# Vector engine's running semaphore count for dependent instructions: helper class replaced by a local list and closure

A Trainium2 kernel in raw Bass, reviewed for correctness before it was run.

## The reference

~~~python
import jax, jax.numpy as jnp
from jax import lax
import numpy as np
D_MODEL = 2048
BATCH = 1
SEQ = 512
DEPTH = 2
N_EVEN = (DEPTH + 1) // 2
N_ODD = DEPTH // 2
W_A = D_MODEL // 2
W_B = D_MODEL // 2
HEAD_DIM = 64
CONV_A = 3
CONV_B = 31
W_C = D_MODEL
POOL_WINDOWS = (2, 4, 8, 16)
N_POOL_GROUPS = len(POOL_WINDOWS)
G_C = W_C // N_POOL_GROUPS
EVEN_IN = 4 * W_A + 3 * W_B
ODD_IN = 2 * W_C
EPS = 1e-6
kernel_name = "hybrid_shortconv_conformer_pool_sandwich"
def _rmsnorm(x, g):
    xf = x.astype(jnp.float32)
    r = lax.rsqrt(jnp.mean(xf * xf, axis=-1, keepdims=True) + EPS)
    return (xf * r).astype(x.dtype) * g
def _layernorm(x, g, b):
    xf = x.astype(jnp.float32)
    mu = jnp.mean(xf, axis=-1, keepdims=True)
    var = jnp.mean(jnp.square(xf - mu), axis=-1, keepdims=True)
    return ((xf - mu) * lax.rsqrt(var + EPS)).astype(x.dtype) * g + b
def _causal_dwconv(x, w):
    k, c = w.shape
    return lax.conv_general_dilated(
        x, w[:, None, :].astype(x.dtype), window_strides=(1,),
        padding=[(k - 1, 0)], dimension_numbers=("NWC", "WIO", "NWC"),
        feature_group_count=c)
def _causal_pool_means(v):
    s = v.shape[1]
    cs = jnp.cumsum(v.astype(jnp.float32), axis=1)
    pos = jnp.arange(1, s + 1, dtype=jnp.int32)
    outs = []
    for win, c in zip(POOL_WINDOWS, jnp.split(cs, N_POOL_GROUPS, axis=-1)):
        shifted = jnp.pad(c, ((0, 0), (win, 0), (0, 0)))[:, :s]
        cnt = jnp.minimum(pos, win).astype(jnp.float32)[None, :, None]
        outs.append((c - shifted) / cnt)
    return jnp.concatenate(outs, axis=-1).astype(v.dtype)
def _even_mixer(h, w_in, a_conv, b_conv, b_conv_bias, b_ln_g, b_ln_b, w_out):
    p = h @ w_in
    a_x, a_b, a_c, a_z, b_val, b_gate, b_z = jnp.split(p, 7, axis=-1)
    ya = a_b * _causal_dwconv(a_c * a_x, a_conv)
    yb = b_val * jax.nn.sigmoid(b_gate)
    yb = _causal_dwconv(yb, b_conv) + b_conv_bias
    yb = jax.nn.silu(_layernorm(yb, b_ln_g, b_ln_b))
    u = jnp.concatenate([ya * jax.nn.silu(a_z), yb * jax.nn.silu(b_z)], axis=-1)
    return u @ w_out
def _odd_mixer(h, w_in, c_w, c_b, c_scale, w_out):
    p = h @ w_in
    v, z = jnp.split(p, 2, axis=-1)
    pooled = _causal_pool_means(v) - v
    bsz, s, _ = v.shape
    g = pooled.reshape(bsz, s, N_POOL_GROUPS, G_C)
    g = jnp.einsum("bsgc,gcd->bsgd", g, c_w) + c_b
    y = g.reshape(bsz, s, W_C) * c_scale
    return (y * jax.nn.silu(z)) @ w_out
def setup_inputs(seed: int = 0) -> dict:
    key = jax.random.key(seed)
    ks = jax.random.split(key, 24)
    f32 = jnp.float32
    def nrm(k, shape, scale):
        return jax.random.normal(k, shape, f32) * scale
    def gain(k, shape):
        return 1.0 + 0.05 * jax.random.normal(k, shape, f32)
    return {
        "x": jax.random.normal(ks[0], (BATCH, SEQ, D_MODEL), f32),
        "e_norm_pre": gain(ks[1], (N_EVEN, D_MODEL)),
        "e_norm_post": gain(ks[2], (N_EVEN, D_MODEL)),
        "e_w_in": nrm(ks[3], (N_EVEN, D_MODEL, EVEN_IN), D_MODEL ** -0.5),
        "e_a_conv": nrm(ks[4], (N_EVEN, CONV_A, W_A), CONV_A ** -0.5),
        "e_b_conv": nrm(ks[5], (N_EVEN, CONV_B, W_B), CONV_B ** -0.5),
        "e_b_conv_bias": nrm(ks[6], (N_EVEN, W_B), 0.02),
        "e_b_ln_g": gain(ks[7], (N_EVEN, W_B)),
        "e_b_ln_b": nrm(ks[8], (N_EVEN, W_B), 0.02),
        "e_w_out": nrm(ks[9], (N_EVEN, W_A + W_B, D_MODEL), (W_A + W_B) ** -0.5),
        "o_norm_pre": gain(ks[10], (N_ODD, D_MODEL)),
        "o_norm_post": gain(ks[11], (N_ODD, D_MODEL)),
        "o_w_in": nrm(ks[12], (N_ODD, D_MODEL, ODD_IN), D_MODEL ** -0.5),
        "o_c_w": nrm(ks[13], (N_ODD, N_POOL_GROUPS, G_C, G_C), G_C ** -0.5),
        "o_c_b": nrm(ks[14], (N_ODD, N_POOL_GROUPS, G_C), 0.02),
        "o_c_scale": gain(ks[15], (N_ODD, W_C)),
        "o_w_out": nrm(ks[16], (N_ODD, W_C, D_MODEL), W_C ** -0.5),
    }
def reference(x, e_norm_pre, e_norm_post, e_w_in, e_a_conv, e_b_conv, e_b_conv_bias,
              e_b_ln_g, e_b_ln_b, e_w_out, o_norm_pre, o_norm_post, o_w_in, o_c_w,
              o_c_b, o_c_scale, o_w_out):
    for layer in range(DEPTH):
        i = layer // 2
        if layer % 2 == 0:
            h = _rmsnorm(x, e_norm_pre[i])
            y = _even_mixer(h, e_w_in[i], e_a_conv[i], e_b_conv[i], e_b_conv_bias[i],
                            e_b_ln_g[i], e_b_ln_b[i], e_w_out[i])
            x = x + _rmsnorm(y, e_norm_post[i])
        else:
            h = _rmsnorm(x, o_norm_pre[i])
            y = _odd_mixer(h, o_w_in[i], o_c_w[i], o_c_b[i], o_c_scale[i], o_w_out[i])
            x = x + _rmsnorm(y, o_norm_post[i])
    return x
_drawn_inputs = setup_inputs
def setup_inputs(seed=0):
    import zlib
    import numpy as np
    out = dict(_drawn_inputs(seed))
    spreads = {}
    factors = {'e_b_conv_bias': 3.101, 'e_b_ln_b': 6.75}
    for name, (base, spread) in spreads.items():
        noise = np.random.default_rng([zlib.crc32(name.encode()), seed]).standard_normal(out[name].shape)
        drawn = base * np.exp(spread * noise) if base else spread * noise
        out[name] = __import__('jax').numpy.asarray(drawn.astype(out[name].dtype))
    for name, factor in factors.items():
        out[name] = (out[name] * factor).astype(out[name].dtype)
    return out
~~~

## The kernel before

This version passed the check below.

~~~python
from contextlib import ExitStack, contextmanager
import numpy as np
import concourse.bass as bass
from concourse import mybir
F32 = mybir.dt.float32
F32R = mybir.dt.float32r
BF16 = mybir.dt.bfloat16
ALU = mybir.AluOpType
ACT = mybir.ActivationFunctionType
AX = mybir.AxisListType
P = 128
D = 2048
T = 512
TT = T // P
KT = D // P
W_A = D // 2
CB = W_A // P
CONV_A, CONV_B = 3, 31
WINDOWS = (2, 4, 8, 16)
NG = len(WINDOWS)
G_C = D // NG
EPS = 1e-6
SLAB = 2048
SLOTS = 4
RAW = 2
LOOKAHEAD = SLOTS - 1
NBLK = D // T
PAD = 32
E1A = CB
E1B = CB // 2
E1C = CB // 4
E1 = E1A + E1B + E1C
E2 = NBLK
O1V = O1Z = KT // 4
O1C = 1
O2 = NBLK
AT_E2 = E1
AT_O1 = AT_E2 + E2
AT_O1C = AT_O1 + O1V + O1Z
AT_O2 = AT_O1C + O1C
STEPS = AT_O2 + O2
LAST = SLOTS * STEPS
A_X, A_B, A_C, A_Z, B_VAL, B_GATE, B_Z = (n * W_A for n in range(7))
PRE0 = 0
MID = TT
POST1 = 3 * TT
SETS = 4 * TT
TILES_SQUARED = [PRE0 + t for t in range(TT)] + [MID + 2 * t + 1 for t in range(TT)]
VECTORS = (("conv_b", CB * CONV_B), ("conv_a", CB * CONV_A), ("bias_b", CB), ("ln_g", CB),
           ("ln_b", CB), ("c_b", KT), ("c_scale", KT))
AT_VEC = {name: sum(n for _, n in VECTORS[:i]) for i, (name, _) in enumerate(VECTORS)}
NVEC = sum(n for _, n in VECTORS)
class Chain:
    def __init__(self, engine, signal):
        self.engine, self.signal, self.count, self.base = engine, signal, 0, 0
    def link(self, ins):
        self.count += 1
        ins.then_inc(self.signal, 1)
        self.engine.wait_ge(self.signal, self.base + self.count)
    @contextmanager
    def loop(self, first, end, links):
        before = self.count
        with self.engine.Fori(first, end) as i:
            self.base = (i - first) * links if first else i * links
            yield i
        assert self.count == before + links
        self.count, self.base = before + links * (end - first), 0
def build(nc, x, vec, e_pre, e_post, e_in, e_out, o_pre, o_post, o_in, o_cw, o_out, out):
    ctx = ExitStack()
    with ctx:
        def sb(name, shape, dt=F32):
            return ctx.enter_context(nc.sbuf_tensor(name, shape, dt))
        def sem(name):
            return ctx.enter_context(nc.semaphore(name))
        h_hi = sb("h_hi", [P, KT, T], F32R)
        h_lo = sb("h_lo", [P, KT, T], F32R)
        rows = sb("rows", [P, KT, T])
        tok = rows[:, :, :].rearrange("p (t a) c -> p t (a c)", t=TT)
        raw = sb("raw", [P, RAW, SLAB])
        w_hi = sb("w_hi", [P, SLOTS, SLAB], F32R)
        w_lo = sb("w_lo", [P, SLOTS, SLAB], F32R)
        scratch = sb("scratch", [P, KT * T])
        shifted = sb("shifted", [P, 3, PAD + T])
        vecs = sb("vecs", [P, NVEC])
        ident = sb("ident", [P, P])
        ones = sb("ones", [P, P])
        inv_count = sb("inv_count", [P, WINDOWS[-1]])
        minus_half = sb("minus_half", [P, 1])
        junk = sb("junk", [P, 2, T], BF16)
        sumsq = sb("sumsq", [P, SETS, NBLK])
        total = sb("total", [P, SETS])
        meansq = sb("meansq", [P, SETS])
        rstd = sb("rstd", [P, SETS])
        gain_pre = scratch[:, 0:D]
        sig, a_c, csum, mean, vsum, ln_rstd, var, sq, sz0, sz1 = (
            scratch[:, D + n * T:D + (n + 1) * T] for n in range(10))
        sz = (sz0, sz1)
        gain_post, gain_next, resid0, resid1 = (scratch[:, n * D:(n + 1) * D] for n in range(4))
        resid = (resid0, resid1)
        silu_z = scratch[:, :].rearrange("p (j t) -> p j t", j=KT)
        glu, prod = shifted[:, 0, :], shifted[:, 1, :]
        v_row, sum_a, sum_b = (shifted[:, n, :] for n in range(3))
        junk_y = [shifted[:, t // 2, PAD:].bitcast(BF16)[:, t % 2 * T:(t % 2 + 1) * T]
                  for t in range(TT)]
        bank = [ctx.enter_context(nc.psum_tensor(f"bank{b}", [P, T], F32)) for b in range(8)]
        x_mid = nc.dram_tensor("x_mid", [T, D], F32, kind="Internal").ap()
        x_loaded = [sem(f"x_loaded{t}") for t in range(TT)]
        vec_loaded = sem("vec_loaded")
        gain_pre_loaded = sem("gain_pre_loaded")
        gain_end_loaded = sem("gain_end_loaded")
        resid_loaded = [sem(f"resid_loaded{s}") for s in range(2)]
        mid_stored = sem("mid_stored")
        out_stored = sem("out_stored")
        consts_set = sem("consts_set")
        pool_done = sem("pool_done")
        raw_loaded = [sem(f"raw_loaded{s}") for s in range(RAW)]
        hi_ready = sem("hi_ready")
        lo_ready = sem("lo_ready")
        slab_done = sem("slab_done")
        acc_ready = sem("acc_ready")
        bank_free = [sem(f"bank_free{b}") for b in range(8)]
        transposed = sem("transposed")
        stat_ready = sem("stat_ready")
        squared = sem("squared")
        mean_squared = sem("mean_squared")
        rstd_ready = sem("rstd_ready")
        normed = sem("normed")
        h_hi_ready = sem("h_hi_ready")
        dve_done = sem("dve_done")
        seeded_b = sem("seeded_b")
        seeded_a = sem("seeded_a")
        conv_done = sem("conv_done")
        csum_ready = sem("csum_ready")
        vsum_ready = sem("vsum_ready")
        ln_rstd_ready = sem("ln_rstd_ready")
        ln_scaled = sem("ln_scaled")
        ln_silu = sem("ln_silu")
        gated = sem("gated")
        u_hi_ready = sem("u_hi_ready")
        u_lo_ready = sem("u_lo_ready")
        y_squared = sem("y_squared")
        x_mid_ready = sem("x_mid_ready")
        z_scaled = sem("z_scaled")
        v_used = sem("v_used")
        pool_hi_ready = sem("pool_hi_ready")
        pool_lo_ready = sem("pool_lo_ready")
        out_ready = sem("out_ready")
        def f32(ap):
            return ap.bitcast(F32)
        def col(name, n, step=1):
            return vecs[:, bass.ds(n * step + AT_VEC[name], 1)]
        def tap(name, c, taps, j):
            return vecs[:, bass.ds(c * taps + (AT_VEC[name] + j), 1)]
        def tile(n):
            if isinstance(n, int):
                return rows[:, n, :]
            return rows[:, bass.ds(n, 1), :].rearrange("p a t -> p (a t)")
        def done(n):
            return n + SLOTS
        def uses4(b, part, n=0):
            stat = 1 if b < 6 else 0
            return {"start": 0, "stat": TT, "mid": TT + stat, "map": 2 * TT + stat}[part] + n
        def part4(ap, j):
            return ap[:, j * T:(j + 1) * T]
        block = ctx.enter_context(nc.Block())
        @block.sync
        def _(sp):
            sp.dma_start(gain_pre, e_pre.to_broadcast([P, D])).then_inc(gain_pre_loaded, 16)
            def load(slot, src, n=None):
                if n is not None:
                    sp.wait_ge(lo_ready, n - (RAW - 1))
                dst = raw[:, slot % RAW, :].rearrange("p (k c) -> p k c", c=src.shape[-1])
                sp.dma_start(dst, src).then_inc(raw_loaded[slot % RAW], 16)
            def columns(w, first):
                return w.rearrange("(k p) n -> p k n", p=P)[:, :, bass.ds(first, P)]
            def block_part(w, nb, q):
                v = w.rearrange("(k p) n -> p k n", p=P)
                return v[:, q * KT // 4:(q + 1) * KT // 4, bass.ds(nb * T, T)]
            E1A_ORDER = (B_GATE, B_VAL, A_C, A_X)
            for q, kind in enumerate(E1A_ORDER):
                load(q, columns(e_in, kind), q if q >= RAW else None)
                if q == RAW - 1:
                    sp.dma_start(vecs[:, :], vec).then_inc(vec_loaded, 16)
            with sp.Fori(0, E1A - 1) as i:
                for q, kind in enumerate(E1A_ORDER):
                    load(q, columns(e_in, i * P + (P + kind)), i * SLOTS + (SLOTS + q))
            with sp.Fori(0, E1B) as i:
                for q, kind in enumerate((A_B, A_Z, A_B + P, A_Z + P)):
                    load(q, columns(e_in, i * (2 * P) + kind), i * SLOTS + (E1A * SLOTS + q))
            with sp.Fori(0, E1C) as i:
                for q in range(SLOTS):
                    load(q, columns(e_in, i * (4 * P) + (B_Z + q * P)),
                         i * SLOTS + ((E1A + E1B) * SLOTS + q))
            def token_major_loads(w, step, gains, rows_in, u_tiles):
                for q in range(SLOTS):
                    load(q, block_part(w, 0, q), step * SLOTS + q)
                sp.wait_ge(u_lo_ready, u_tiles)
                for dst, src in gains:
                    sp.dma_start(dst, src.to_broadcast([P, D])).then_inc(gain_end_loaded, 16)
                for t in range(2):
                    sp.dma_start(resid[t], rows_in[t * P:(t + 1) * P, :])\
                        .then_inc(resid_loaded[t], 16)
                with sp.Fori(1, NBLK) as nb:
                    for q in range(SLOTS):
                        load(q, block_part(w, nb, q), nb * SLOTS + (step * SLOTS + q))
            token_major_loads(e_out, AT_E2, ((gain_post, e_post), (gain_next, o_pre)), x, KT)
            with sp.Fori(0, O1V + O1Z) as g:
                for q in range(SLOTS):
                    load(q, columns(o_in, g * (4 * P) + q * P), g * SLOTS + (AT_O1 * SLOTS + q))
            for g in range(NG):
                load(g, o_cw[g].rearrange("(k p) n -> p k n", p=P), AT_O1C * SLOTS + g)
            token_major_loads(o_out, AT_O2, ((gain_post, o_post),), x_mid, 2 * KT)
            for t in range(TT):
                sp.wait_ge(out_ready, 4 * t + 4)
                sp.dma_start(out[t * P:(t + 1) * P, :], tok[:, t, :]).then_inc(out_stored, 16)
            sp.wait_ge(out_stored, 16 * TT)
        @block.gpsimd
        def _(pool):
            for b in range(8):
                pool.sem_inc(bank_free[b], 1)
            pool.sem_inc(gated, 2)
            pool.sem_inc(v_used, 1)
            nc.gpsimd.memset(ident[:, :], 0.0).then_inc(pool_done, 1)
            pool.wait_ge(pool_done, 1)
            nc.gpsimd.affine_select(out=ident[:, :], in_=ident[:, :], compare_op=ALU.not_equal,
                                    fill=1.0, base=0, pattern=[[-1, P]],
                                    channel_multiplier=1).then_inc(consts_set, 1)
            nc.gpsimd.memset(minus_half[:, :], -0.5).then_inc(consts_set, 1)
            nc.gpsimd.memset(ones[:, :], 1.0).then_inc(consts_set, 1)
            nc.gpsimd.memset(shifted[:, :, 0:PAD], 0.0).then_inc(consts_set, 1)
            nc.gpsimd.memset(csum, 0.0).then_inc(consts_set, 1)
            nc.gpsimd.memset(vsum, 0.0).then_inc(consts_set, 1)
            for n in range(WINDOWS[-1]):
                nc.gpsimd.memset(inv_count[:, n:n + 1], 1.0 / (n + 1)).then_inc(consts_set, 1)
            pool.wait_ge(consts_set, 6)
            def powers(first, count):
                for n in range(first, first + count):
                    pool.wait_ge(mean_squared, n + 1)
                    nc.gpsimd.tensor_tensor(rstd[:, n:n + 1], meansq[:, n:n + 1],
                                            minus_half[:, :], ALU.pow).then_inc(rstd_ready, 1)
            powers(PRE0, TT)
            for c in range(CB):
                pool.wait_ge(conv_done, c + 1)
                nc.gpsimd.tensor_tensor(csum, csum, tile(c + CB), ALU.add)\
                    .then_inc(csum_ready, 1)
                pool.wait_ge(csum_ready, c + 1)
            pool.wait_ge(bank_free[4], uses4(4, "stat") + 2)
            for c in range(CB):
                nc.gpsimd.tensor_tensor(tile(c + CB), tile(c + CB), mean, ALU.subtract)\
                    .then_inc(pool_done, 1)
                pool.wait_ge(pool_done, c * 2 + 2)
                nc.gpsimd.tensor_tensor(sq, tile(c + CB), tile(c + CB), ALU.mult)\
                    .then_inc(pool_done, 1)
                pool.wait_ge(pool_done, c * 2 + 3)
                nc.gpsimd.tensor_tensor(vsum, vsum, sq, ALU.add).then_inc(vsum_ready, 1)
                pool.wait_ge(vsum_ready, c + 1)
            pool.wait_ge(bank_free[5], uses4(5, "stat") + 2)
            nc.gpsimd.tensor_tensor(ln_rstd, var, minus_half[:, 0:1].to_broadcast([P, T]),
                                    ALU.pow).then_inc(ln_rstd_ready, 1)
            powers(MID, 2 * TT)
            for k in range(KT):
                pool.wait_ge(pool_hi_ready, k + 1)
                nc.gpsimd.tensor_tensor(h_lo[:, k, :], rows[:, k, :], f32(h_hi[:, k, :]),
                                        ALU.subtract).then_inc(pool_lo_ready, 1)
            powers(POST1, TT)
        @block.tensor
        def _(pe):
            pe.sem_inc(slab_done, SLOTS)
            pe.wait_ge(consts_set, 3)
            def product(dst, w, m, first, last):
                nc.tensor.matmul(dst, w[0], m[0], start=first, stop=False)
                nc.tensor.matmul(dst, w[0], m[1], start=False, stop=False)
                return nc.tensor.matmul(dst, w[1], m[0], start=False, stop=last)
            def weights(slot, k, width):
                return (w_hi[:, slot, k * width:(k + 1) * width],
                        w_lo[:, slot, k * width:(k + 1) * width])
            def operand(k, first=0, width=T):
                return h_hi[:, k, first:first + width], h_lo[:, k, first:first + width]
            def feature_major(step):
                for q in range(SLOTS):
                    pe.wait_ge(lo_ready, step * SLOTS + (q + 1))
                    pe.wait_ge(bank_free[q], step + 1)
                    for k in range(KT):
                        last = product(bank[q][:, :], weights(q, k, P), operand(k),
                                       k == 0, k == KT - 1)
                    last.then_inc(slab_done, 1)
            def transposes(part, t, row):
                n = t + (TT if part == "mid" else 0)
                for j in range(4):
                    pe.wait_ge(normed, 4 * n + j + 1)
                    pe.wait_ge(bank_free[4 + j], uses4(4 + j, part, t) + 1)
                    for i in range(4):
                        k = 4 * j + i
                        last = nc.tensor.transpose(bank[4 + j][:, i * P:(i + 1) * P],
                                                   row[:, k * P:(k + 1) * P], ident[:, :])
                    last.then_inc(transposed, 1)
            def h_split(part):
                for b in range(4, 8):
                    pe.wait_ge(bank_free[b], uses4(b, part, TT) + 1)
            for t in range(TT):
                transposes("start", t, tok[:, t, :])
            h_split("start")
            with pe.Fori(0, E1A + 1) as i:
                feature_major(i)
            pe.wait_ge(csum_ready, CB)
            pe.wait_ge(bank_free[4], uses4(4, "stat") + 1)
            nc.tensor.matmul(bank[4][:, :], ones[:, :], csum, start=True, stop=True)\
                .then_inc(stat_ready, 1)
            with pe.Fori(E1A + 1, E1A + 3) as i:
                feature_major(i)
            pe.wait_ge(vsum_ready, CB)
            pe.wait_ge(bank_free[5], uses4(5, "stat") + 1)
            nc.tensor.matmul(bank[5][:, :], ones[:, :], vsum, start=True, stop=True)\
                .then_inc(stat_ready, 1)
            with pe.Fori(E1A + 3, E1) as i:
                feature_major(i)
            def token_major(step, extra, u_first):
                for q in range(SLOTS):
                    pe.wait_ge(lo_ready, step * SLOTS + (q + 1))
                    for kk in range(4):
                        k = 4 * q + kk
                        pe.wait_ge(u_lo_ready, u_first + k + 1)
                        for t in range(TT):
                            if k == 0:
                                pe.wait_ge(bank_free[t], step + (1 + extra))
                            last = product(bank[t][:, :], operand(k, t * P, P),
                                           weights(q, kk, T), k == 0, k == KT - 1)
                            if k == KT - 1 and t < TT - 1:
                                last.then_inc(acc_ready, 1)
                    last.then_inc(slab_done, 1)
            def token_major_last(step, extra, between):
                for t in range(TT):
                    pe.wait_ge(bank_free[t], step + 1 + extra)
                    for q in range(SLOTS):
                        if t == 0:
                            pe.wait_ge(lo_ready, step * SLOTS + q + 1)
                        for kk in range(4):
                            k = 4 * q + kk
                            last = product(bank[t][:, :], operand(k, t * P, P),
                                           weights(q, kk, T), k == 0, k == KT - 1)
                        if t == TT - 1:
                            last.then_inc(slab_done, 1)
                    if t < TT - 1:
                        last.then_inc(acc_ready, 1)
                    between(t)
            def mid_transposes(t):
                if t > 0:
                    transposes("mid", t - 1, resid[(t - 1) % 2])
            with pe.Fori(0, NBLK - 1) as nb:
                token_major(nb + AT_E2, 0, 0)
            token_major_last(AT_E2 + NBLK - 1, 0, mid_transposes)
            mid_transposes(TT)
            h_split("mid")
            with pe.Fori(AT_O1, AT_O1C) as i:
                feature_major(i)
            for g in range(NG):
                half = 0 if g % 2 else 4
                pe.wait_ge(lo_ready, AT_O1C * SLOTS + g + 1)
                for k in range(4):
                    pe.wait_ge(pool_lo_ready, 4 * g + k + 1)
                    for m in range(4):
                        b = half + m
                        if k == 0:
                            used = uses4(b, "map", g // 2) if half else AT_O1C + g // 2
                            pe.wait_ge(bank_free[b], used + 1)
                        w = (w_hi[:, g, k * T + m * P:k * T + (m + 1) * P],
                             w_lo[:, g, k * T + m * P:k * T + (m + 1) * P])
                        last = product(bank[b][:, :], w, operand(4 * g + k), k == 0, k == 3)
                last.then_inc(slab_done, 1)
            with pe.Fori(0, NBLK - 1) as nb:
                token_major(nb + AT_O2, 1, KT)
            token_major_last(AT_O2 + NBLK - 1, 1, lambda t: None)
        @block.scalar
        def _(act):
            for t in range(TT):
                act.dma_start(tok[:, t, :], x[t * P:(t + 1) * P, :]).then_inc(x_loaded[t], 16)
            def split(slot, n, turn):
                act.wait_ge(raw_loaded[slot % RAW], turn * 16 + 16)
                act.wait_ge(slab_done, done(n - SLOTS) + 1)
                nc.scalar.activation(w_hi[:, slot, :], raw[:, slot % RAW, :], ACT.Copy)\
                    .then_inc(hi_ready, 1)
            def split_ahead(step, q):
                a = q + LOOKAHEAD
                split(a % SLOTS, step * SLOTS + a, step * (SLOTS // RAW) + a // RAW)
            def squares(src, n, by):
                for j in range(4):
                    by(j)
                    count = 4 * TILES_SQUARED.index(n) + j
                    if count >= 2:
                        act.wait_ge(squared, count - 1)
                    nc.scalar.activation(junk[:, j % 2, :], part4(src, j), ACT.Square,
                                         accum_out=sumsq[:, n, j:j + 1]).then_inc(squared, 1)
            def h_rounded(n, t):
                for j in range(4):
                    act.wait_ge(transposed, 4 * n + j + 1)
                    nc.scalar.activation(
                        h_hi[:, 4 * j:4 * j + 4, t * P:(t + 1) * P],
                        bank[4 + j][:, :].rearrange("p (k c) -> p k c", c=P), ACT.Copy)\
                        .then_inc(h_hi_ready, 1)
            for t in range(TT):
                act.wait_ge(x_loaded[t], 16)
                squares(tok[:, t, :], PRE0 + t, lambda j: None)
                if t > 0:
                    h_rounded(t - 1, t - 1)
            split(0, 0, 0)
            h_rounded(TT - 1, TT - 1)
            split(1, 1, 0)
            split(2, 2, 1)
            act.wait_ge(vec_loaded, 16)
            with act.Fori(0, E1A) as c:
                split_ahead(c, 0)
                act.wait_ge(slab_done, done(c * SLOTS + 1))
                act.wait_ge(bank_free[1], c + 1)
                nc.scalar.activation(sig, bank[0][:, :], ACT.Sigmoid).then_inc(bank_free[0], 1)
                split_ahead(c, 1)
                act.wait_ge(bank_free[1], c + 2)
                nc.scalar.activation(tile(c + CB), glu[:, PAD - CONV_B + 1:PAD - CONV_B + 1 + T],
                                     ACT.Identity, bias=col("bias_b", c),
                                     scale=tap("conv_b", c, CONV_B, 0)).then_inc(seeded_b, 1)
                split_ahead(c, 2)
                act.wait_ge(slab_done, done(c * SLOTS + 3))
                act.wait_ge(bank_free[3], c + 1)
                nc.scalar.activation(a_c, bank[2][:, :], ACT.Copy).then_inc(bank_free[2], 1)
                split_ahead(c, 3)
                act.wait_ge(bank_free[3], c + 2)
                nc.scalar.activation(tile(c), prod[:, PAD - CONV_A + 1:PAD - CONV_A + 1 + T],
                                     ACT.Identity, bias=0.0,
                                     scale=tap("conv_a", c, CONV_A, 0)).then_inc(seeded_a, 1)
            def gate(q, step, n, buf):
                act.wait_ge(slab_done, done(step * SLOTS + (q + 1)))
                act.wait_ge(gated, n + 1)
                nc.scalar.activation(sz[buf], bank[q][:, :], ACT.Silu)\
                    .then_inc(bank_free[q], 1)
            def e1b(i):
                split_ahead(i + E1A, 0)
                split_ahead(i + E1A, 1)
                gate(1, i + E1A, i * 2, 0)
                split_ahead(i + E1A, 2)
                split_ahead(i + E1A, 3)
                gate(3, i + E1A, i * 2 + 1, 1)
            e1b(0)
            act.wait_ge(stat_ready, 1)
            nc.scalar.activation(mean, bank[4][:, :], ACT.Copy, scale=1.0 / W_A)\
                .then_inc(bank_free[4], 1)
            with act.Fori(1, E1B) as i:
                e1b(i)
            with act.Fori(0, E1C) as i:
                for q in range(SLOTS):
                    split_ahead(i + (E1A + E1B), q)
                    gate(q, i + (E1A + E1B), i * 4 + (CB + q), q % 2)
                    c = i * 4 + q
                    act.wait_ge(ln_scaled, c + 1)
                    nc.scalar.activation(tile(c + CB), tile(c + CB), ACT.Silu,
                                         bias=col("ln_b", c), scale=col("ln_g", c))\
                        .then_inc(ln_silu, 1)
            act.wait_ge(slab_done, done(E1 * SLOTS))
            for k in range(KT):
                act.wait_ge(gated, 2 + k + 1)
                nc.scalar.activation(h_hi[:, k, :], rows[:, k, :], ACT.Copy)\
                    .then_inc(u_hi_ready, 1)
            def y_squares(t, step, first, layer, sets, nb):
                if t < TT - 1:
                    act.wait_ge(acc_ready, first * (TT - 1) + (layer * NBLK * (TT - 1) + t + 1))
                else:
                    act.wait_ge(slab_done, done(step * SLOTS + SLOTS))
                nc.scalar.activation(junk_y[t], bank[t][:, :], ACT.Square,
                                     accum_out=sumsq[:, sets[t], bass.ds(nb, 1)])\
                    .then_inc(y_squared, 1)
            def blocks(at, layer, sets):
                with act.Fori(0, NBLK - 1) as nb:
                    for q in range(SLOTS):
                        split_ahead(nb + at, q)
                    for t in range(TT):
                        y_squares(t, nb + at, nb, layer, sets, nb)
                split_ahead(at + NBLK - 1, 0)
            mid_sets = [MID + 2 * t for t in range(TT)]
            blocks(AT_E2, 0, mid_sets)
            end = AT_E2 + NBLK - 1
            def mid_norm(t):
                y_squares(t, end, NBLK - 1, 0, mid_sets, NBLK - 1)
                squares(tok[:, t, :], MID + 2 * t + 1,
                        lambda j: act.wait_ge(x_mid_ready, 4 * t + j + 1))
                act.dma_start(x_mid[t * P:(t + 1) * P, :], tok[:, t, :]).then_inc(mid_stored, 16)
            def mid_rounded(t):
                h_rounded(TT + t, t)
                if t + 2 < TT:
                    act.dma_start(resid[t % 2], x[(t + 2) * P:(t + 3) * P, :])\
                        .then_inc(resid_loaded[t % 2], 16)
            mid_norm(0)
            mid_norm(1)
            mid_rounded(0)
            mid_norm(2)
            mid_rounded(1)
            split_ahead(end, 1)
            split_ahead(end, 2)
            mid_norm(3)
            mid_rounded(2)
            mid_rounded(3)
            split_ahead(end, 3)
            with act.Fori(0, O1V) as g:
                for q in range(SLOTS):
                    split_ahead(g + AT_O1, q)
                    act.wait_ge(slab_done, done(g * SLOTS + (AT_O1 * SLOTS + q + 1)))
                    act.wait_ge(v_used, g * 4 + (q + 1))
                    nc.scalar.activation(v_row[:, PAD:], bank[q][:, :], ACT.Copy)\
                        .then_inc(bank_free[q], 1)
            with act.Fori(0, O1Z) as g:
                for q in range(SLOTS):
                    split_ahead(g + (AT_O1 + O1V), q)
                    act.wait_ge(slab_done, done(g * SLOTS + ((AT_O1 + O1V) * SLOTS + q + 1)))
                    nc.scalar.activation(silu_z[:, bass.ds(g * 4 + q, 1), :].rearrange("p a t -> p (a t)"),
                                         bank[q][:, :], ACT.Silu).then_inc(bank_free[q], 1)
            def u_rounded(g):
                for m in range(4):
                    j = 4 * g + m
                    b = m if g % 2 else 4 + m
                    used = AT_O1C + g // 2 if g % 2 else uses4(b, "map", g // 2)
                    act.wait_ge(bank_free[b], used + 2)
                    nc.scalar.activation(h_hi[:, j, :], rows[:, j, :], ACT.Copy)\
                        .then_inc(u_hi_ready, 1)
            act.wait_ge(slab_done, done(AT_O1C * SLOTS))
            act.wait_ge(v_used, KT + 1)
            for g in range(NG):
                for k in range(4 * g, 4 * g + 4):
                    nc.scalar.activation(h_hi[:, k, :], rows[:, k, :], ACT.Copy)\
                        .then_inc(pool_hi_ready, 1)
                split_ahead(AT_O1C, g)
                if g > 0:
                    u_rounded(g - 1)
            u_rounded(NG - 1)
            post_sets = [POST1 + t for t in range(TT)]
            blocks(AT_O2, 1, post_sets)
            for t in range(TT):
                y_squares(t, AT_O2 + NBLK - 1, NBLK - 1, 1, post_sets, NBLK - 1)
                if t in (1, 2):
                    act.wait_ge(out_ready, 4 * t)
                    act.dma_start(resid[(t + 1) % 2], x_mid[(t + 1) * P:(t + 2) * P, :])\
                        .then_inc(resid_loaded[(t + 1) % 2], 16)
        @block.vector
        def _(dve):
            chain = Chain(dve, dve_done)
            def split(slot, n):
                dve.wait_ge(hi_ready, n + 1)
                nc.vector.tensor_tensor(w_lo[:, slot, :], raw[:, slot % RAW, :],
                                        f32(w_hi[:, slot, :]), ALU.subtract)\
                    .then_inc(lo_ready, 1)
            def split_ahead(step, q):
                a = q + LOOKAHEAD
                split(a % SLOTS, step * SLOTS + a)
            def mean_square(n):
                chain.link(nc.vector.reduce_sum(total[:, n:n + 1], sumsq[:, n, :], AX.X))
                nc.vector.tensor_scalar(meansq[:, n:n + 1], total[:, n:n + 1], 1.0 / D, EPS,
                                        ALU.mult, ALU.add).then_inc(mean_squared, 1)
            def scaled(dst, src, n, gain):
                dve.wait_ge(rstd_ready, n + 1)
                for j in range(4):
                    nc.vector.scalar_tensor_tensor(
                        out=part4(dst, j), in0=part4(src, j), scalar=rstd[:, n:n + 1],
                        in1=part4(gain, j), op0=ALU.mult, op1=ALU.mult).then_inc(normed, 1)
            def h_rest(n, t):
                for j in range(4):
                    dve.wait_ge(h_hi_ready, 4 * n + j + 1)
                    at = (slice(None), slice(4 * j, 4 * j + 4), slice(t * P, (t + 1) * P))
                    nc.vector.tensor_tensor(
                        h_lo[at], bank[4 + j][:, :].rearrange("p (k c) -> p k c", c=P),
                        f32(h_hi[at]), ALU.subtract).then_inc(bank_free[4 + j], 1)
            dve.wait_ge(gain_pre_loaded, 16)
            for t in range(TT):
                dve.wait_ge(squared, 4 * t + 4)
                mean_square(PRE0 + t)
                scaled(tok[:, t, :], tok[:, t, :], PRE0 + t, gain_pre)
                if t > 0:
                    h_rest(t - 1, t - 1)
            split(0, 0)
            h_rest(TT - 1, TT - 1)
            split(1, 1)
            split(2, 2)
            def convolve(c, taps, row, width, name, first, last):
                dst = tile(c + CB) if name == "conv_b" else tile(c)
                for j in range(first, last):
                    at = PAD - width + 1 + j
                    ins = nc.vector.scalar_tensor_tensor(
                        out=dst, in0=row[:, at:at + T], scalar=tap(name, c, width, j), in1=dst,
                        op0=ALU.mult, op1=ALU.add)
                    if taps is not None and j == width - 1:
                        ins.then_inc(taps, 1)
                    else:
                        chain.link(ins)
            dve.wait_ge(vec_loaded, 16)
            dve.wait_ge(consts_set, 6)
            with chain.loop(0, E1A, CONV_B - 2 + CONV_A - 1) as c:
                split_ahead(c, 0)
                split_ahead(c, 1)
                dve.wait_ge(slab_done, done(c * SLOTS + 2))
                dve.wait_ge(bank_free[0], c + 2)
                nc.vector.tensor_tensor(glu[:, PAD:], bank[1][:, :], sig, ALU.mult)\
                    .then_inc(bank_free[1], 1)
                dve.wait_ge(bank_free[1], c + 2)
                dve.wait_ge(seeded_b, c + 1)
                convolve(c, conv_done, glu, CONV_B, "conv_b", 1, 11)
                split_ahead(c, 2)
                convolve(c, conv_done, glu, CONV_B, "conv_b", 11, 21)
                split_ahead(c, 3)
                dve.wait_ge(slab_done, done(c * SLOTS + 4))
                dve.wait_ge(bank_free[2], c + 2)
                nc.vector.tensor_tensor(prod[:, PAD:], bank[3][:, :], a_c, ALU.mult)\
                    .then_inc(bank_free[3], 1)
                convolve(c, conv_done, glu, CONV_B, "conv_b", 21, CONV_B)
                dve.wait_ge(bank_free[3], c + 2)
                dve.wait_ge(seeded_a, c + 1)
                convolve(c, None, prod, CONV_A, "conv_a", 1, CONV_A)
            def e1b(i):
                step = i + E1A
                for q in range(SLOTS):
                    c = i * 2 + q // 2
                    split_ahead(step, q)
                    if q % 2 == 0:
                        dve.wait_ge(slab_done, done(step * SLOTS + (q + 1)))
                        nc.vector.tensor_tensor(tile(c), tile(c), bank[q][:, :], ALU.mult)\
                            .then_inc(bank_free[q], 1)
                    else:
                        dve.wait_ge(bank_free[q - 1], step + 2)
                        dve.wait_ge(bank_free[q], step + 2)
                        nc.vector.tensor_tensor(tile(c), tile(c), sz[q // 2], ALU.mult)\
                            .then_inc(gated, 1)
            with dve.Fori(0, E1B - 1) as i:
                e1b(i)
            dve.wait_ge(stat_ready, 2)
            nc.vector.tensor_scalar(var, bank[5][:, :], 1.0 / W_A, EPS, ALU.mult, ALU.add)\
                .then_inc(bank_free[5], 1)
            e1b(E1B - 1)
            dve.wait_ge(ln_rstd_ready, 1)
            with dve.Fori(0, E1C) as i:
                for q in range(SLOTS):
                    c = i * 4 + q
                    nc.vector.tensor_tensor(tile(c + CB), tile(c + CB), ln_rstd, ALU.mult)\
                        .then_inc(ln_scaled, 1)
                    split_ahead(i + (E1A + E1B), q)
                    dve.wait_ge(ln_silu, c + 1)
                    dve.wait_ge(bank_free[q], i + (E1A + E1B + 2))
                    nc.vector.tensor_tensor(tile(c + CB), tile(c + CB), sz[q % 2], ALU.mult)\
                        .then_inc(gated, 1)
            def u_rest(j, n):
                dve.wait_ge(u_hi_ready, n + 1)
                nc.vector.tensor_tensor(h_lo[:, j, :], rows[:, j, :], f32(h_hi[:, j, :]),
                                        ALU.subtract).then_inc(u_lo_ready, 1)
            for k in range(KT):
                u_rest(k, k)
            def y_gained(t, nb, count):
                dve.wait_ge(y_squared, count + (t + 1))
                nc.vector.tensor_tensor(tok[:, t, bass.ds(nb * T, T)], bank[t][:, :],
                                        gain_post[:, bass.ds(nb * T, T)], ALU.mult)\
                    .then_inc(bank_free[t], 1)
            def blocks(at, layer):
                with dve.Fori(0, NBLK - 1) as nb:
                    for q in range(SLOTS):
                        split_ahead(nb + at, q)
                    for t in range(TT):
                        y_gained(t, nb, nb * TT + layer * NBLK * TT)
                split_ahead(at + NBLK - 1, 0)
            def added(t, n, layer, used, ready):
                y_gained(t, NBLK - 1, (layer * NBLK + NBLK - 1) * TT)
                mean_square(n)
                dve.wait_ge(bank_free[t], used + 2)
                dve.wait_ge(rstd_ready, n + 1)
                dve.wait_ge(resid_loaded[t % 2], 16 * (2 * layer + t // 2 + 1))
                for j in range(4):
                    nc.vector.scalar_tensor_tensor(
                        out=part4(tok[:, t, :], j), in0=part4(tok[:, t, :], j),
                        scalar=rstd[:, n:n + 1], in1=part4(resid[t % 2], j),
                        op0=ALU.mult, op1=ALU.add).then_inc(ready, 1)
            dve.wait_ge(gain_end_loaded, 32)
            blocks(AT_E2, 0)
            end = AT_E2 + NBLK - 1
            def mid_norm(t):
                added(t, MID + 2 * t, 0, end, x_mid_ready)
                dve.wait_ge(squared, 4 * (TT + t) + 4)
                mean_square(MID + 2 * t + 1)
                scaled(resid[t % 2], tok[:, t, :], MID + 2 * t + 1, gain_next)
            mid_norm(0)
            mid_norm(1)
            h_rest(TT + 0, 0)
            mid_norm(2)
            h_rest(TT + 1, 1)
            split_ahead(end, 1)
            split_ahead(end, 2)
            mid_norm(3)
            h_rest(TT + 2, 2)
            h_rest(TT + 3, 3)
            split_ahead(end, 3)
            dve.wait_ge(mid_stored, 16 * TT)
            for g, window in enumerate(WINDOWS):
                for q in range(SLOTS):
                    j = 4 * g + q
                    split_ahead(AT_O1 + g, q)
                    dve.wait_ge(bank_free[q], AT_O1 + g + 2)
                    src, step = v_row, 1
                    while step < window:
                        dst = sum_a if src is not sum_a else sum_b
                        chain.link(nc.vector.tensor_tensor(
                            dst[:, PAD:], src[:, PAD:], src[:, PAD - step:PAD - step + T],
                            ALU.add))
                        src, step = dst, 2 * step
                    start = src[:, PAD:PAD + window]
                    rest = slice(PAD + window, PAD + T)
                    nc.vector.scalar_tensor_tensor(
                        out=rows[:, j, window:], in0=src[:, rest], scalar=1.0 / window,
                        in1=v_row[:, rest], op0=ALU.mult, op1=ALU.subtract)
                    chain.link(nc.vector.tensor_tensor(start, start, inv_count[:, 0:window],
                                                       ALU.mult))
                    nc.vector.tensor_tensor(rows[:, j, 0:window], start,
                                            v_row[:, PAD:PAD + window], ALU.subtract)\
                        .then_inc(v_used, 1)
            with dve.Fori(0, O1Z) as g:
                for q in range(SLOTS):
                    split_ahead(g + (AT_O1 + O1V), q)
                    dve.wait_ge(bank_free[q], g + (AT_O1 + O1V + 2))
                    z = silu_z[:, bass.ds(g * 4 + q, 1), :].rearrange("p a t -> p (a t)")
                    nc.vector.tensor_scalar(z, z, col("c_scale", g * 4 + q), None, ALU.mult)\
                        .then_inc(z_scaled, 1)
            def group(g):
                dve.wait_ge(slab_done, done(AT_O1C * SLOTS + g + 1))
                for m in range(4):
                    j, b = 4 * g + m, (m if g % 2 else 4 + m)
                    nc.vector.scalar_tensor_tensor(
                        out=rows[:, j, :], in0=bank[b][:, :], scalar=col("c_b", j),
                        in1=silu_z[:, j, :], op0=ALU.add, op1=ALU.mult)\
                        .then_inc(bank_free[b], 1)
                for j in range(4 * g, 4 * g + 4):
                    u_rest(j, KT + j)
            dve.wait_ge(z_scaled, KT)
            for g in range(NG):
                split_ahead(AT_O1C, g)
                if g > 0:
                    group(g - 1)
            group(NG - 1)
            dve.wait_ge(gain_end_loaded, 48)
            blocks(AT_O2, 1)
            for t in range(TT):
                added(t, POST1 + t, 1, AT_O2 + NBLK, out_ready)
def kernel(**inputs):
    import concourse.bacc as bacc
    from concourse.bass_utils import run_bass_kernel_spmd
    conv_b = np.asarray(inputs["e_b_conv"]).reshape(CONV_B, CB, P).transpose(2, 1, 0)
    conv_a = np.asarray(inputs["e_a_conv"]).reshape(CONV_A, CB, P).transpose(2, 1, 0)
    packed = [conv_b.reshape(P, -1), conv_a.reshape(P, -1)]
    for name, tiles in (("e_b_conv_bias", CB), ("e_b_ln_g", CB), ("e_b_ln_b", CB),
                        ("o_c_b", KT), ("o_c_scale", KT)):
        packed.append(np.asarray(inputs[name]).reshape(tiles, P).T)
    arrays = {
        "x": np.asarray(inputs["x"]).reshape(T, D),
        "vec": np.concatenate(packed, axis=1),
        "e_pre": np.asarray(inputs["e_norm_pre"]),
        "e_post": np.asarray(inputs["e_norm_post"]),
        "e_in": np.asarray(inputs["e_w_in"])[0],
        "e_out": np.asarray(inputs["e_w_out"])[0],
        "o_pre": np.asarray(inputs["o_norm_pre"]),
        "o_post": np.asarray(inputs["o_norm_post"]),
        "o_in": np.asarray(inputs["o_w_in"])[0],
        "o_cw": np.asarray(inputs["o_c_w"])[0],
        "o_out": np.asarray(inputs["o_w_out"])[0],
    }
    arrays = {name: np.ascontiguousarray(a) for name, a in arrays.items()}
    nc = bacc.Bacc("TRN2", target_bir_lowering=False, num_devices=1,
                   dynamic_dma_scratch_size=1024)
    aps = [nc.dram_tensor(name, a.shape, F32, kind="ExternalInput").ap()
           for name, a in arrays.items()]
    result = nc.dram_tensor("out", (T, D), F32, kind="ExternalOutput").ap()
    build(nc, *aps, result)
    got = run_bass_kernel_spmd(nc, [arrays], core_ids=[0]).results[0]["out"]
    return got.reshape(inputs["x"].shape)
~~~

## The change

The Vector engine keeps its linked instructions in order with one semaphore, `dve_done`: each such instruction increments it, and the engine waits for the new total before it goes on. The change removes the general `Chain` class and its context manager. In their place stand a two-element list, holding the count and the loop base, and a small `link` function inside the vector block. The single hardware loop that contains links now sets its base and corrects the total in plain sight, and the emitted instructions are meant to stay the same.

~~~diff
--- before.py
+++ after.py
@@ -1,5 +1,5 @@
-from contextlib import ExitStack, contextmanager
+from contextlib import ExitStack
 import numpy as np
 import concourse.bass as bass
 from concourse import mybir
 F32 = mybir.dt.float32
@@ -49,23 +49,8 @@
 VECTORS = (("conv_b", CB * CONV_B), ("conv_a", CB * CONV_A), ("bias_b", CB), ("ln_g", CB),
            ("ln_b", CB), ("c_b", KT), ("c_scale", KT))
 AT_VEC = {name: sum(n for _, n in VECTORS[:i]) for i, (name, _) in enumerate(VECTORS)}
 NVEC = sum(n for _, n in VECTORS)
-class Chain:
-    def __init__(self, engine, signal):
-        self.engine, self.signal, self.count, self.base = engine, signal, 0, 0
-    def link(self, ins):
-        self.count += 1
-        ins.then_inc(self.signal, 1)
-        self.engine.wait_ge(self.signal, self.base + self.count)
-    @contextmanager
-    def loop(self, first, end, links):
-        before = self.count
-        with self.engine.Fori(first, end) as i:
-            self.base = (i - first) * links if first else i * links
-            yield i
-        assert self.count == before + links
-        self.count, self.base = before + links * (end - first), 0
 def build(nc, x, vec, e_pre, e_post, e_in, e_out, o_pre, o_post, o_in, o_cw, o_out, out):
     ctx = ExitStack()
     with ctx:
         def sb(name, shape, dt=F32):
@@ -537,9 +522,13 @@
                     act.dma_start(resid[(t + 1) % 2], x_mid[(t + 1) * P:(t + 2) * P, :])\
                         .then_inc(resid_loaded[(t + 1) % 2], 16)
         @block.vector
         def _(dve):
-            chain = Chain(dve, dve_done)
+            chain = [0, 0]
+            def link(ins):
+                chain[0] += 1
+                ins.then_inc(dve_done, 1)
+                dve.wait_ge(dve_done, chain[1] + chain[0])
             def split(slot, n):
                 dve.wait_ge(hi_ready, n + 1)
                 nc.vector.tensor_tensor(w_lo[:, slot, :], raw[:, slot % RAW, :],
                                         f32(w_hi[:, slot, :]), ALU.subtract)\
@@ -547,9 +536,9 @@
             def split_ahead(step, q):
                 a = q + LOOKAHEAD
                 split(a % SLOTS, step * SLOTS + a)
             def mean_square(n):
-                chain.link(nc.vector.reduce_sum(total[:, n:n + 1], sumsq[:, n, :], AX.X))
+                link(nc.vector.reduce_sum(total[:, n:n + 1], sumsq[:, n, :], AX.X))
                 nc.vector.tensor_scalar(meansq[:, n:n + 1], total[:, n:n + 1], 1.0 / D, EPS,
                                         ALU.mult, ALU.add).then_inc(mean_squared, 1)
             def scaled(dst, src, n, gain):
                 dve.wait_ge(rstd_ready, n + 1)
@@ -584,12 +573,14 @@
                         op0=ALU.mult, op1=ALU.add)
                     if taps is not None and j == width - 1:
                         ins.then_inc(taps, 1)
                     else:
-                        chain.link(ins)
+                        link(ins)
             dve.wait_ge(vec_loaded, 16)
             dve.wait_ge(consts_set, 6)
-            with chain.loop(0, E1A, CONV_B - 2 + CONV_A - 1) as c:
+            before, links = chain[0], CONV_B - 2 + CONV_A - 1
+            with dve.Fori(0, E1A) as c:
+                chain[1] = c * links
                 split_ahead(c, 0)
                 split_ahead(c, 1)
                 dve.wait_ge(slab_done, done(c * SLOTS + 2))
                 dve.wait_ge(bank_free[0], c + 2)
@@ -608,8 +599,10 @@
                 convolve(c, conv_done, glu, CONV_B, "conv_b", 21, CONV_B)
                 dve.wait_ge(bank_free[3], c + 2)
                 dve.wait_ge(seeded_a, c + 1)
                 convolve(c, None, prod, CONV_A, "conv_a", 1, CONV_A)
+            assert chain[0] == before + links
+            chain[:] = before + links * E1A, 0
             def e1b(i):
                 step = i + E1A
                 for q in range(SLOTS):
                     c = i * 2 + q // 2
@@ -696,18 +689,18 @@
                     dve.wait_ge(bank_free[q], AT_O1 + g + 2)
                     src, step = v_row, 1
                     while step < window:
                         dst = sum_a if src is not sum_a else sum_b
-                        chain.link(nc.vector.tensor_tensor(
+                        link(nc.vector.tensor_tensor(
                             dst[:, PAD:], src[:, PAD:], src[:, PAD - step:PAD - step + T],
                             ALU.add))
                         src, step = dst, 2 * step
                     start = src[:, PAD:PAD + window]
                     rest = slice(PAD + window, PAD + T)
                     nc.vector.scalar_tensor_tensor(
                         out=rows[:, j, window:], in0=src[:, rest], scalar=1.0 / window,
                         in1=v_row[:, rest], op0=ALU.mult, op1=ALU.subtract)
-                    chain.link(nc.vector.tensor_tensor(start, start, inv_count[:, 0:window],
+                    link(nc.vector.tensor_tensor(start, start, inv_count[:, 0:window],
                                                        ALU.mult))
                     nc.vector.tensor_tensor(rows[:, j, 0:window], start,
                                             v_row[:, PAD:PAD + window], ALU.subtract)\
                         .then_inc(v_used, 1)
~~~

## The check

The check is the build for the chip, then a run in the instruction-level simulator with its race detector on. The run must end, and the outputs must be finite and agree with the reference within bounds. The ways it can end:

A. it passes
B. a data race: two accesses to the same memory (SBUF, PSUM or DRAM) that nothing orders, a PSUM bank conflict among them
C. a semaphore race: a wait that different increments can meet, or an increment or clear that is not ordered with a wait and can change what the wait sees
D. deadlock or hang: instructions wait on each other for ever, whether the build finds the cycle, the simulator stops, or the run times out
E. NaN or inf turns up in an output or on the way
F. wrong values: finite, but they differ from the reference by more than the check allows
G. a read of memory that was never written or still holds another tile's data, or an access out of bounds
H. the build refuses the kernel: no space, an operand or instruction that the hardware rules do not allow, or a check of the builder such as low-precision accumulation
I. the chip stops the program with an error

## The review, before the run

The change touches only Python that runs while the kernel is built. The question is whether the increments, waits and wait values on `dve_done` are still those of the version that passed.

**What the semaphore protects.** The linked instructions are read-after-write pairs on one engine: `reduce_sum` into `total` and then the `tensor_scalar` that reads it, the taps that accumulate into `tile(c)` or `tile(c + CB)`, the doubling sums in `sum_a` and `sum_b`, and the scaled `start` that the last subtraction of each pool tile reads. The Trainium skill's VectorE page says that the pipeline drain does not make such pairs safe, so a lost or low wait would be a data race. A high wait would hang the engine.

**The link itself.** The old `link` raised the count, attached `then_inc(self.signal, 1)` and waited for `self.base + self.count`. The new one does `chain[0] += 1`, `ins.then_inc(dve_done, 1)` and `dve.wait_ge(dve_done, chain[1] + chain[0])`. The engine, semaphore, order and sum are the same. Item assignment on `chain` needs no `nonlocal`, and no later line rebinds `chain`, `link`, `links` or `before`.

**Before the loop.** Four calls of `mean_square(PRE0 + t)` give counts 1 to 4 with base 0, so `before` is 4. The line `before, links = chain[0], CONV_B - 2 + CONV_A - 1` unpacks to 4 and 29 + 2 = 31.

**Inside the loop.**
- For `conv_b`, taps 1 to 30 run in three pieces (1–10, 11–20, 21–30). Tap 30 meets `j == width - 1` and increments `conv_done`, which leaves 29 links.
- For `conv_a`, `taps` is None, so taps 1 and 2 both link. The total is 31.
- `chain[1] = c * links` is set first in the body, before any link. The old code used `i * links` when `first` was 0, which is the same expression on the loop variable.
- Trip c waits for 31c + 5 up to 31c + 35. The increments reached by then are 4 + 31c + 1 up to 4 + 31c + 31, an exact match. Trip 7 ends at 217 + 35 = 252.

**After the loop.** The body is traced once, so `chain[0]` is 35 and `assert chain[0] == before + links` holds. The assert and `chain[:] = before + links * E1A, 0` stand outside the `with`, as in the old context manager after its `Fori`. The slice assignment gives [252, 0], and 4 + 31·8 = 252. The closure sees it because the list is changed in place.

**The static tail.**
- The mid norms add 2·4 = 8 links, reaching 260.
- The pools add one link per doubling plus one for the scaled start, so 2, 3, 4 and 5 per tile for windows 2, 4, 8 and 16. Over four tiles each that is 56, reaching 316.
- The last norms add 4, reaching 320.
- Every wait has base 0 and follows its own increment.

**Call sites left behind.** `mean_square`, `convolve`, the loop and both pool calls were converted, and no `chain.link` or `chain.loop` remains. `contextmanager` was used only by `Chain`, and `ExitStack` is still imported and used. The parentheses of the two rewritten pool calls balance.

**Semaphore races.** Only Vector instructions increment `dve_done`, and only the Vector engine waits on it. Each wait directly follows the increment that meets it, so no other increment can satisfy it early.

**Untouched areas.** PSUM bank turns (`bank_free`, `uses4`), slab turns (`raw_loaded`, `hi_ready`, `lo_ready`, `slab_done`), the DMA semaphores, the scratch aliases, the zeroed pads and the split products are all unchanged. They carry over from a version that passed.

**Least trust.** The loop base and the reset after it, `chain[1] = c * links` and `chain[:] = before + links * E1A, 0`, deserve the least trust. A stale base would put a loop register into later waits, and a missed reset would leave those waits 217 too low. Both lines are present and at the right indentation.

Chances: A 97%, B 0.6%, C 0.4%, D 0.7%, E 0.1%, F 0.3%, G 0.1%, H 0.7%, I 0.1%.

Forecast: A.

## The result

The version passed the check.

## Which parts matter

Each of these was run through the same check:

- the change without its part at lines 1 to 1 (from `from contextlib import ExitStack, contextmanager`) of the kernel before: passed the check

## Why

The version passed, so what needs explaining is why the rewritten bookkeeping for `dve_done` gives the same waits as the class it replaces.

**What depends on it.** The links stand between dependent Vector instructions: `reduce_sum` into `total` and the `tensor_scalar` that reads it, the successive taps of `convolve` that add into one row, the doubling sums in `sum_a` and `sum_b`, and the scaled `start` that the last subtraction of each pool tile reads. The Trainium skill's VectorE page states that the pipeline drain does not make such a read safe without a semaphore. Each of these waits must therefore require its own increment.

**The link.** `ins.then_inc(dve_done, 1)` is followed by `dve.wait_ge(dve_done, chain[1] + chain[0])`. `chain[0]` is the count and `chain[1]` the loop base, the same sum as the old `self.base + self.count`. `dve_done` has no other incrementer and no other waiter, so no foreign increment can satisfy a wait early.

**The loop.** Four calls of `mean_square` precede it, so `before` is 4. One trip holds 29 links of `conv_b` (taps 1 to 30, the last of which increments `conv_done` instead) and 2 of `conv_a`, which is the 31 in `links`. `chain[1] = c * links` stands first in the body, so the links of trip c wait for 31c + 5 to 31c + 35, exactly the totals reached by then.

Without that line every trip would wait for 5 to 35. From the second trip on the semaphore already holds at least 35, so the waits would pass at once and the taps would be unordered (not run).

**After the loop.** The body is traced once, which leaves `chain[0]` at 35, while the machine has counted 4 + 31·8 = 252. `chain[:] = before + links * E1A, 0` closes that gap and clears the base. If the count had stayed at 35 with base 0, every later wait would be 217 too low and would order nothing (not run). The opposite slip, a total above 252, would leave the next link waiting for a value that nothing reaches before it, because the Vector engine alone increments `dve_done` (not run).

**Scope.** `link` is a closure, and `chain` is only ever changed in place, through items and a slice. The later calls in `mean_square` and the pool section therefore see the corrected pair. With `chain = [252, 0]` in place of the slice assignment, the closure would still see the new list, since both names belong to the same enclosing function. With two plain integers and no `nonlocal`, the increment inside `link` would fail when the kernel is built (not run).

**The guard.** `assert chain[0] == before + links` still compares the traced links with the multiplier at build time. It covers the number per trip. It does not cover the base line or the reset.

**The import.** The run that kept the old import line also passed, so that part has no effect on the result. `contextmanager` served only `Chain`, and `ExitStack` is still imported in both forms.

**What is not settled.** No run leaves out the base line, the reset or a single link. That the base line, the reset and a link directly between two dependent instructions are needed follows from the arithmetic and the skill page, not from a failing run. That the emitted instructions are identical was read from the code; no comparison of the two instruction streams is shown.

## On a chip

The pass is a simulator result, and no chip run is shown. The Trainium skill's VectorE page reports stale same-engine reads measured on trn2 when no semaphore stands between the two instructions; whether the links left in place suffice on silicon was not tested.

## The review in hindsight

The forecast was right. The deciding step was the count of increments against waits for one trip and for all eight: "Trip c waits for 31c + 5 up to 31c + 35", followed by the total of 252 after the reset. That turned a likeness between two pieces of Python into an equality of wait values.

The review also closed the scope question, since the list is changed in place, and checked that no old call site was left. Its view that `contextmanager` was used only by `Chain` agrees with the run that kept the import and passed.

Its closing remark takes the two slips after the loop separately: the figure "217 too low" holds for a stale count with the base already cleared. It does not give the case where the line `chain[1] = c * links` itself is missing, in which waits from the second trip on would be met at once. Neither gap affects the forecast.

## What to carry to other kernels

When a helper that counts semaphore increments is rewritten, compare the wait values it produces: before the loop, for a general trip, and after the loop. A hardware loop's body is traced once, so after the loop the Python count must be the count before it plus links per trip times trips, and the base must be set in the body before its first link and cleared after the loop. Check too that every caller sees the corrected state, and that no other instruction increments the same semaphore.
